# A change to a kernel

A Trainium2 kernel in Tile. Each change is traced through the code before it is run; then its result is given, and at the end why.

## The inputs

From the reference program:

~~~python
D_MODEL = 1024
BATCH = 1
SEQ = 1024
DEPTH = 1
DEC_BATCH = 8
DEC_SEQ = 8
PAST_LEN = 256
PAGE_SIZE = 128
GDN_HEADS = 4
GDN_DK = 128
GDN_DV = 128
GDN_QKV = GDN_HEADS * (2 * GDN_DK + GDN_DV)
CONV_W = 4
GDN_CHUNK = 64
NSA_HEADS = 8
NSA_KV_HEADS = 2
NSA_HD = 64
NSA_REP = NSA_HEADS // NSA_KV_HEADS
CMP_LEN = 32
CMP_STRIDE = 16
SEL_BLOCK = 64
N_SEL = 16
WINDOW = 512
Q_BLOCK = 128
SAMPLE_Q_BLOCK = 1
NSA_KV_W = 2 * NSA_KV_HEADS * NSA_HD
MIX_W = GDN_HEADS * GDN_DV + NSA_HEADS * NSA_HD
D_FF = (8 * D_MODEL + 3 * 256 - 1) // (3 * 256) * 256
IN_SIZES = (GDN_QKV, GDN_HEADS, GDN_HEADS, GDN_HEADS * GDN_DV,
            NSA_HEADS * NSA_HD, NSA_KV_W, NSA_KV_W, NSA_KV_W, 3 * NSA_HEADS)
IN_SPLITS = tuple(int(s) for s in np.cumsum(IN_SIZES)[:-1])
N_IN = sum(IN_SIZES)
NEG_INF = -1e30
FORCE_BONUS = 1e4
EPS = 1e-6
kernel_name = "hybrid_gdn_nsa_decode_step"
~~~

The reference program's inputs, by name, type and shape:

~~~text
x_prompt: float32 [1, 1024, 1024]
x_sample: float32 [8, 8, 1024]
cache_cmp_kv: float32 [1, 20, 128, 2, 2, 64]
cache_slc_kv: float32 [1, 20, 128, 2, 2, 64]
page_table: int32 [8, 2]
cache_win_kv: float32 [1, 8, 256, 2, 2, 64]
state_gdn: float32 [1, 8, 4, 128, 128]
state_conv: float32 [1, 8, 3, 1536]
norm_mix: float32 [1, 1024]
w_in: float32 [1, 1024, 3360]
conv_w: float32 [1, 4, 1536]
gdn_a_log: float32 [1, 4]
gdn_dt_bias: float32 [1, 4]
gdn_norm: float32 [1, 128]
nsa_cmp_w: float32 [1, 32, 2, 64, 64]
nsa_cmp_pe: float32 [1, 32, 2, 64]
nsa_norm: float32 [1, 64]
w_out: float32 [1, 1024, 1024]
norm_ffn: float32 [1, 1024]
w_ffn_in: float32 [1, 1024, 5632]
w_ffn_out: float32 [1, 2816, 1024]
norm_final: float32 [1024]
~~~

## The kernel

This version passes the check below. Parts that the changes do not touch are left out, as marked.

~~~python
from contextlib import ExitStack
import concourse.bass as bass
import concourse.tile as tile
from concourse import mybir
from concourse._compat import with_exitstack
from concourse.masks import make_identity
F32 = mybir.dt.float32
F32R = mybir.dt.float32r
I32 = mybir.dt.int32
BF16 = mybir.dt.bfloat16
AF = mybir.ActivationFunctionType
OP = mybir.AluOpType
PSUM = bass.MemoryType.PSUM
DRAM = bass.MemoryType.DRAM
D = 1024
# ... lines 16 to 31 left out
class Piece:
    def __init__(self, name, t0, nt, samples):
# ... lines 34 to 37 left out
        self.sub = self.n // k
        self.subs = [(i * self.sub, self.sub) for i in range(k)]
        self.tiles = [(t, i * 128, 128) for i, t in enumerate(range(t0, t0 + nt))]
        if samples:
            self.tiles.append((8, self.np, NS))
class Filler:
    def __init__(self):
        self.gens, self.left, self.on = [], 0.0, False
    def add(self, gen):
        self.gens.append(gen)
        return gen
    def run(self, us):
        self.left += us
        while self.left > 0 and self.gens:
            self._step()
        self.left = min(self.left, 0.0)
    def drain(self, gen=None):
        while self.gens and (gen is None or gen in self.gens):
            self._step()
    def _step(self):
        self.on = True
        try:
            self.left -= next(self.gens[0])
        except StopIteration:
            self.gens.pop(0)
        self.on = False
class TwoPools:
    EARLY = ("sc", "B", "D", "A", "ia", "ix", "ixT", "itmp", "xz", "egs", "E0", "kn0", "vb0", "am0", "aT0", "qd0")
    def __init__(self, early):
        self.early, self.late = early, None
    def tile(self, shape, dtype, name, tag=None, bufs=1):
        return (self.early if tag in self.EARLY else self.late).tile(shape, dtype, name=name, tag=tag or name, bufs=bufs)
# ... lines 70 to 73 left out
def hybrid_step(ctx, tc, I, O, NA=4):
    nc = tc.nc
    A = Piece("a", 0, NA, False)
    B = Piece("b", NA, 8 - NA, True)
# ... lines 78 to 81 left out
    wpool = ctx.enter_context(tc.tile_pool(name="wpool", bufs=1))
    small = ctx.enter_context(tc.tile_pool(name="small", bufs=1))
    psum = ctx.enter_context(tc.tile_pool(name="psum", bufs=1, space=PSUM))
    ctx.enter_context(nc.allow_low_precision("exact hi/lo parts of float32 operands"))
    ctx.enter_context(nc.allow_non_contiguous_dma("small strided loads"))
    fl = Filler()
    def mm(*a, **k):
        if fl.on:
# ... lines 90 to 94 left out
    fill = fl.run
# ... lines 96 to 109 left out
    def rsqrt(out, ss, scale, eps, n, tag="rs"):
        t = small.tile([128, 16], F32, name="rs_t", tag=tag, bufs=4)
# ... lines 112 to 147 left out
    def x_rows(t, c0=0, c1=D):
        if t < 8:
            return I["x_prompt"][0, t * 128:(t + 1) * 128, c0:c1]
        return I["x_sample"].rearrange("s t c -> (s t) c")[:, c0:c1]
    def sumsq(src, ss, m, width):
        scr = small.tile([128, width], F32, name="sq", tag=f"sq{width}", bufs=1)
        nc.scalar.activation(scr[0:m], src, AF.Square, accum_out=ss)
    def norm(xt, m, gb, out, dump, ss=None):
        if ss is None:
            ss = small.tile([128, 1], F32, name="n_ss", tag="n_ss", bufs=4)
            nc.scalar.activation(dump[0:m], xt[0:m], AF.Square, accum_out=ss[0:m])
        r = small.tile([128, 1], F32, name="n_r", tag="n_r", bufs=4)
# ... lines 160 to 162 left out
    def parts_T(out, m, hi, lo, c0, ps=pd, st=None):
        for q in range(2):
            if ps is pf:
# ... lines 166 to 171 left out
            split(hi[:, 4 * q:4 * q + 4, c0:c0 + m], lo[:, 4 * q:4 * q + 4, c0:c0 + m], v)
        if st is not None and m == NS:
            beside(st, hi[:, :, c0:c0 + m], lo[:, :, c0:c0 + m])
# ... lines 175 to 178 left out
    def make_hT(P, pool, xpool, dpool, tag, bufs):
# ... lines 180 to 183 left out
        for t, c0, m in P.tiles:
            xt = xpool.tile([128, D], F32, name="xt", tag=tag, bufs=bufs)
            nc.sync.dma_start(xt[0:m], x_rows(t))
            dump = dpool.tile([128, D], BF16, name="dump", tag="dump", bufs=1)
            norm(xt, m, gb0[0], xt, dump)
            ready.append((xt, m, hi, lo, c0, pf if P is B else pd, st))
            parts_T(*ready.pop(0))
        return hi, lo, st
    def right(name):
        return tc.alloc_tile_pool(name=name, bufs=1, side="right", reuse_waits="tile")
    hb, ha, hs = right("hb"), right("ha"), right("hs")
    gb0 = []
    x0 = tc.alloc_tile_pool(name="x0", bufs=1, reuse_waits="tile")
    def first_rows():
        hi = ha.tile([128, 8, A.n], F32R, name="hT", tag="hT", bufs=1)
        lo = ha.tile([128, 8, A.n], F32R, name="lT", tag="lT", bufs=1)
        xs = [x0.tile([128, D], F32, name="xt", tag=f"x{i}", bufs=1) for i in range(A.nt)]
        nc.sync.dma_start(xs[0], x_rows(A.t0))
# ... lines 202 to 206 left out
        for i in range(4):
            raws.append(load_raw([(I["w_in"][0, 256 * i:256 * i + 256, C_SLC:C_SLC + 256], 0)], 2, 256, "wt", x0, f"w{i}"))
            if i:
                nc.sync.dma_start(xs[i], x_rows(A.t0 + i))
        gb = small.tile([128, D], F32, name="gb", tag="gb", bufs=1)
        gb0.append(gb)
# ... lines 213 to 217 left out
        def norm_in(i):
            dump = x0.tile([128, D], BF16, name="dump", tag="dump", bufs=1)
            return norm(xs[i], 128, gb, xs[i], dump)
        def cols(i):
            parts_T(xs[i], 128, hi, lo, 128 * i, pm)
        def selection(i):
# ... lines 224 to 230 left out
            o = (A.t0 + i) * 128
# ... lines 232 to 249 left out
    after = tc.issue_after(last.ins if hasattr(last, "ins") else last)
# ... lines 251 to 323 left out
    for i in range(2):
        cw_row = small.tile([4, 768], F32, name="cw_row", tag="xn", bufs=2)
# ... lines 326 to 349 left out
    kvm = tc.alloc_tile_pool(name="kvm", bufs=1)
# ... lines 351 to 361 left out
    gg, dcs, eds, egs, bes = (kvm.tile([128, 9, 4], F32, name=n) for n in ("gg", "dcs", "eds", "egs", "bes"))
# ... lines 363 to 380 left out
    def in_proj(P, hT, pool, pool1):
        hi, lo, st_ = hT
        w_in = I["w_in"][0]
        def feature(c0, evac):
            w = [load_w([(w_in[512 * k:512 * k + 512, c0:c0 + 128], 0)], 4, 128, "wi") for k in range(2)]
            for s0, ns in P.subs:
                acc = pd()
                for k in range(8):
                    wh, wl = w[k // 4]
                    mm3(acc[:, 0:ns], wh[:, k % 4], wl[:, k % 4], hi[:, k, s0:s0 + ns], lo[:, k, s0:s0 + ns],
                        k == 0, k == 7)
                    if k == 7:
                        evac(s0, ns, acc)
                    yield pe_us(3 * ns)
        def token(parts, n, evac):
            w = [load_w([(w_in[256 * k:256 * k + 256, c0:c0 + m], c) for c0, m, c in parts], 2, n, "wt")
                 for k in range(4)]
            for t, c0, m in P.tiles:
                acc = pd()
                for k in range(8):
# ... lines 401 to 403 left out
                    else:
                        rows(acc, n, hi[:, k, c0:c0 + m], lo[:, k, c0:c0 + m], wh[:, k % 2], wl[:, k % 2],
                             k == 0, k == 7)
                    if k == 7:
# ... lines 408 to 412 left out
                        evac(t, c0, m, acc)
                    yield pe_us((2 if m == NS else 3) * n)
        def evac_small(t, c0, m, acc):
# ... lines 416 to 434 left out
        def part1():
            yield from token([(C_WIN, 256, 0), (C_NG, 24, 256), (C_BA, 8, 280)], 288, evac_small)
            nx = 3 + P.np + (11 * NSEQ if P.samples else 0)
            ny = nx - 3
            for f in range(12):
# ... lines 440 to 444 left out
                def evac(s0, ns, acc, xp=xp, xs=xs):
                    npr = min(ns, P.np - s0)
                    nc.scalar.activation(xp[:, 3 + s0:3 + s0 + npr], acc[:, 0:npr], AF.Copy)
# ... lines 448 to 450 left out
                yield from feature(C_QKV + 128 * f, evac)
# ... lines 452 to 460 left out
                th = xp[:, 0:ny]
                nc.scalar.activation(th, y, AF.Tanh)
                nc.vector.scalar_tensor_tensor(y, th, 1.0, y, op0=OP.add, op1=OP.mult)
# ... lines 464 to 469 left out
            for q in range(2):
                def evac(t, c0, m, acc, q=q):
                    th = pool1.tile([128, 256], F32, name="gth", tag="gth", bufs=2)
                    nc.scalar.activation(th[0:m], acc[0:m, 0:256], AF.Tanh, scale=0.5)
                    nc.vector.tensor_scalar(th[0:m], th[0:m], 0.5, 0.5, op0=OP.mult, op1=OP.add)
                    nc.vector.tensor_tensor(th[0:m], acc[0:m, 0:256], th[0:m], op=OP.mult)
                    nc.sync.dma_start(gs_d[row0(t):row0(t) + m, 256 * q:256 * q + 256], th[0:m])
                yield from token([(C_GATE + 256 * q, 256, 0)], 256, evac)
        def part2():
            if P is B:
                yield from token([(C_SLC, 256, 0)], 256, lambda t, c0, m, acc: kv_evac("s", t, m, acc))
            def cmp_evac(t, c0, m, acc):
# ... lines 482 to 486 left out
            yield from token([(C_CMP, 256, 0)], 256, cmp_evac)
            for f in range(4):
                qt = pool.tile([128, P.n], F32, name="qt", tag="y", bufs=2)
                def evac(s0, ns, acc, qt=qt, f=f):
                    nc.scalar.activation(qt[:, s0:s0 + ns], acc[:, 0:ns], AF.Copy, scale=qsc[:, f:f + 1])
                yield from feature(C_NQ + 128 * f, evac)
# ... lines 493 to 509 left out
    def token_scalars(P):
# ... lines 511 to 513 left out
        def tmp(w, name):
            return small.tile([128, 5, w], F32, name=name, tag=name, bufs=1)[:, 0:n]
# ... lines 516 to 539 left out
        nc.vector.tensor_tensor(gg[:, t0:t1], z, bc(nega[:, None, :], [128, n, 4]), op=OP.mult)
        for a, b, m, U, same in ((t0, min(t1, 8), 128, umr, bc(ones, [128, 128])), (8, t1, NS, um_sr, same_s)):
            if a < b:
                w = 4 * (b - a)
                p = pm(name="pdc")
                g = gg[0:m, a:b].rearrange("p t h -> p (t h)")
# ... lines 546 to 551 left out
                dT = small.tile([32, 128], F32, name="dT", tag="sq128", bufs=1)
# ... lines 553 to 573 left out
    def u4(pool, name, bufs=1, p=128, n=512, tag=None):
# ... lines 575 to 578 left out
    def gdn_G(gp, t, m):
# ... lines 580 to 582 left out
        for i in (1, 0, 2):
            x = gp.tile([128, 4, 128], F32, name="sc", tag="sc" if i else "B", bufs=2 if i else 1)
            nc.sync.dma_start(x[:, :, 0:m], sT_d[4 * i:4 * i + 4, :, row0(t):row0(t) + m].rearrange("f p t -> p f t"))
            sc.append(x)
# ... lines 587 to 595 left out
        pwT = u4(gp, "pwT", tag="A")
# ... lines 597 to 601 left out
        ss = small.tile([128, 8], F32, name="ss", tag="ss8", bufs=2)
        kn, vb = (u4(gp, n, tag=f"{n}{par}") for n in ("kn", "vb"))
        for i, (x, dst) in enumerate(((kr, kn), (qT, None), (vr, vb))):
# ... lines 605 to 611 left out
            if dst is not None:
                nc.scalar.activation(dst[0:m], p[0:m], AF.Copy)
        r = small.tile([128, 8], F32, name="r8", tag="r8", bufs=2)
        rsqrt(r[0:m], ss[0:m], 1.0, EPS, 8)
        br = small.tile([128, 8], F32, name="br", tag="br", bufs=2)
# ... lines 617 to 633 left out
        be = small.tile([128, 4], F32, name="be", tag="be", bufs=4)
        nc.vector.tensor_tensor(be[0:m], bes[0:m, t], br[0:m, 4:8], op=OP.mult)
        nc.vector.tensor_tensor(h4(vb, m), h4(vb, m), bc(br[0:m, 0:4, None], [m, 4, 128]), op=OP.mult)
        rq = small.tile([128, 8], F32, name="rq", tag="rq", bufs=4)
# ... lines 638 to 732 left out
    def gdn_out(gp, t, m, po, rq):
        gs = u4(gp, "gs", tag="gs")
        nc.sync.dma_start(gs[0:m], gs_d[row0(t):row0(t) + m])
        ss = small.tile([128, 4], F32, name="oss", tag="oss", bufs=2)
# ... lines 737 to 739 left out
        r = small.tile([128, 4], F32, name="orr", tag="orr", bufs=2)
        rsqrt(r[0:m], ss[0:m], 1.0 / 128, EPS, 4)
        nc.vector.tensor_tensor(r[0:m], r[0:m], rq[0:m, 0:4], op=OP.mult)
        on = u4(gp, "on", tag="nw")
# ... lines 744 to 783 left out
    def gdn_sample(gp, R, xz):
# ... lines 785 to 787 left out
        def state(s):
            x = gp.tile([128, 4, 128], F32, name="Ss", tag=("B", "E0", "E1")[s % 3])
# ... lines 790 to 800 left out
        wq = gp.tile([128, 4, NSEQ, 2, TS], F32, name="wq", tag="A", bufs=1)
# ... lines 802 to 824 left out
        vn = u4(gp, "vn", tag="A")
# ... lines 826 to 851 left out
    def gdn_start(pool, tiles):
        gp = TwoPools(pool)
        t, c0, m = tiles[0]
        R = gdn_G(gp, t, m)
        return gp, (R, gdn_blocks(gp, R))
    def gdn(name, tiles, start):
        nonlocal gz, Zf_s
        gp, before = start
# ... lines 860 to 872 left out
        for t, c0, m in tiles[1:]:
# ... lines 874 to 894 left out
    def compress_prompt(pool, n0, n):
        cwt = load_cmpw(pool, "cmpw")
        s0 = n0 // 8 * 8
        cmpT = pool.tile([128, 2, 8, 2, n0 + n + 1 - s0], F32, name="cmpT", tag="cmpT", bufs=1)
        for t in range(s0 // 8, (n0 + n + 1) // 8):
            st = pool.tile([128, 256], F32, name="cst", tag="cst", bufs=2)
            nc.sync.dma_start(st, kv_rows("c", t).rearrange("t c g d -> t (c g d)"))
            cmp_T(st, cmpT, 8 * t - s0)
# ... lines 903 to 910 left out
        compress(cwt, cmpT, n0 - s0, n, evac)
# ... lines 912 to 962 left out
    def pieces(nt, front):
        k = -(-(front + 128 * nt) // 512)
        out, c = [], 0
        for i in range(k):
            w = 128 * (nt // k + (1 if i >= k - nt % k else 0)) + (front if i == 0 else 0)
            out.append((c, w))
# ... lines 969 to 993 left out
    def attention(tiles, name, after=None):
        ap_ = tc.alloc_tile_pool(name="ap" + name, bufs=1, reuse_waits="tile")
        t_end = tiles[-1][0] + 1
        for g in range(2):
# ... lines 998 to 1007 left out
            for t, c0, m in tiles:
                attend(ap_, g, t, KV)
                if after is not None and (g, t) == EARLY_AT:
                    after()
        ap_.release()
    def attend(ap_, g, t, KV):
# ... lines 1014 to 1023 left out
        sums4 = small.tile([128, 4, 3], F32, name="sums", tag="sums", bufs=2)
        branches = [("s", 0, t + 1, ramp, 896 - 128 * t), ("w", w0 * 128, t + 1 - w0, wramp, 512 - 128 * (t - w0))]
        for hp in range(2):
            pt = {}
            for j in range(2):
# ... lines 1029 to 1031 left out
                mx = small.tile([128, 8], F32, name="mx", tag="mx", bufs=3)
# ... lines 1033 to 1061 left out
                nm = small.tile([128, 3], F32, name="nm", tag="nm", bufs=3)
                co = small.tile([128, 2], F32, name="co", tag="co", bufs=3)
# ... lines 1064 to 1079 left out
            for br, k0, nt, base, b0 in branches:
                for i in range(nt):
                    jobs.append((br, i, 128, KV[br][1][:, k0 // 128 + i].rearrange("p e d -> p (e d)")))
            acc = pacc()
            groups, i = [], 0
            while i < len(jobs):
                k = 2 if jobs[i][0] != "c" else 1
                groups.append(jobs[i:i + k])
# ... lines 1088 to 1095 left out
            for gi, two in enumerate(groups):
# ... lines 1097 to 1111 left out
                ready.append((gi, ph, pl))
# ... lines 1113 to 1128 left out
        f = small.tile([128, 4], F32, name="fsel", tag="fsel", bufs=2)
# ... lines 1130 to 1134 left out
    def nsa_out(pool, t, m, osb, h0, nh):
# ... lines 1136 to 1138 left out
        ss = small.tile([128, 8], F32, name="ss8", tag="ss8n", bufs=2)
        nc.vector.tensor_reduce(ss[0:m, 0:nh], sq[0:m].rearrange("p (h d) -> p h d", h=nh), axis=mybir.AxisListType.X,
                                op=OP.add)
        r = small.tile([128, 8], F32, name="r8n", tag="r8n", bufs=2)
# ... lines 1143 to 1147 left out
    def sample_attention(sp):
# ... lines 1149 to 1210 left out
        for a in range(4):
# ... lines 1212 to 1232 left out
                        nc.tensor.transpose(pk[:, 256 * s + 128 * i:256 * s + 128 * i + 128],
                                            kv[br, s, i][:, 0:128], ident)
                kT = sp.tile([128, 512], F32, name="skT", tag="skT", bufs=SB)
                nc.scalar.activation(kT, pk, AF.Copy)
                fill(0.6)
                p = pm(name="sps")
                for s in range(2):
                    nc.tensor.matmul(p[:, 0:256], qpad[:, 2 * a + s], kT[:, 256 * s:256 * s + 256],
                                     start=s == 0, stop=s == 1)
                for s in range(2):
                    nc.tensor.matmul(p[:, 256:320], qpad[:, 2 * a + s], KnT[br], start=s == 0, stop=s == 1)
                st = sp.tile([128, 384], F32, name="sst" + br, tag="sst" + br, bufs=SB)
                nc.gpsimd.memset(st[:, 320:384], 0.0)
                nc.vector.tensor_tensor_reduce(out=st[:, 0:256], in0=p[:, 0:256], in1=base if br == "s" else wbase,
                                               scale=1.0, scalar=NEG,
                                               op0=OP.add, op1=OP.max, accum_out=mx[:, 2 * bi:2 * bi + 1])
                nc.vector.tensor_tensor_reduce(out=st[:, 256:320], in0=p[:, 256:320],
                                               in1=nbase[:, a].rearrange("p s t -> p (s t)"), scale=1.0,
                                               scalar=mx[:, 2 * bi:2 * bi + 1], op0=OP.add, op1=OP.max,
                                               accum_out=mx[:, 2 * bi + 1:2 * bi + 2])
                sc[br] = (st, mx[:, 2 * bi + 1:2 * bi + 2], bi)
            fill(0.6)
            p = pm(name="sps")
            for s in range(2):
                nc.tensor.matmul(p[:, 0:128], qpad[:, 2 * a + s], ckT_s, start=s == 0, stop=s == 1)
            st = sp.tile([128, 128], F32, name="sstc", tag="sstc", bufs=SB)
            nc.vector.tensor_tensor_reduce(out=st, in0=p[:, 0:128], in1=cbase[:, a].rearrange("p s n -> p (s n)"),
                                           scale=1.0, scalar=NEG, op0=OP.add, op1=OP.max, accum_out=mx[:, 0:1])
            sc["c"] = (st, mx[:, 0:1], 0)
            for br in "csw":
                st, cur, bi = sc[br]
                nc.vector.tensor_tensor(nm[:, bi:bi + 1], cur, nslope, op=OP.mult)
                e = st if br == "c" else st[:, 0:320]
                nc.scalar.activation(e, e, AF.Exp, scale=slope, bias=nm[:, bi:bi + 1], accum_out=sums[:, bi:bi + 1])
            co = sp.tile([128, 3], F32, name="sco", tag="sco", bufs=SB)
            nc.vector.reciprocal(co, sums)
            nc.vector.tensor_tensor(co, co, gcol[:, a], op=OP.mult)
            pT = {}
            for br in "csw":
                st, cur, bi = sc[br]
                nc.vector.tensor_scalar(st, st, co[:, bi:bi + 1], None, op0=OP.mult)
                fill(0.8)
                pp = pm(name="spp")
                if br == "c":
                    nc.tensor.transpose(pp[:, 0:128], st, ident)
                    t_ = sp.tile([128, 128], F32, name="spTc", tag="spTc", bufs=SB)
                    nc.scalar.activation(t_, pp[:, 0:128], AF.Copy)
                else:
                    for i in range(3):
                        nc.tensor.transpose(pp[:, 128 * i:128 * i + 128], st[:, 128 * i:128 * i + 128], ident)
                    t_ = sp.tile([128, 384], F32, name="spT" + br, tag="spT" + br, bufs=SB)
                    nc.scalar.activation(t_[:, 0:256], pp[:, 0:256], AF.Copy)
                    nc.vector.tensor_copy(t_[:, 256:384], pp[:, 256:384])
                pT[br] = t_
            fill(0.8)
            for s in range(2):
                o = oacc[:, (2 * a + s) * 64:(2 * a + s) * 64 + 64]
                mms = [(cv_s, pT["c"][:, 64 * s:64 * s + 64])]
                for br in "sw":
                    for i in range(2):
                        mms.append((kv[br, s, i][:, 128:256], pT[br][:, 128 * i + 64 * s:128 * i + 64 * s + 64]))
                    mms.append((Vn[br][:, 128:256], pT[br][:, 256 + 64 * s:256 + 64 * s + 64]))
                for i, (l, r) in enumerate(mms):
                    nc.tensor.matmul(o, l, r, start=i == 0, stop=i == len(mms) - 1)
        oT = sp.tile([128, 8, NS], F32, name="soT", tag="soT", bufs=1)
        nc.scalar.activation(oT.rearrange("p h (s t) -> p h s t", t=TS),
                             oacc.rearrange("p (s h t) -> p h s t", s=NSEQ, h=8), AF.Copy)
        osb = sp.tile([128, 512], F32, name="sosb", tag="sosb", bufs=1)
        for g in range(2):
            po = pm(name="spo")
            for r in range(4):
                nc.tensor.transpose(po[0:NS, 64 * r:64 * r + 64], oT[64 * g:64 * g + 64, 4 * g + r],
                                    ident[64 * g:64 * g + 64, 64 * g:64 * g + 64])
            nc.scalar.activation(osb[0:NS, 256 * g:256 * g + 256], po[0:NS, 0:256], AF.Copy)
        nsa_out(sp, 8, NS, osb, 0, 8)
    def dense(P, side):
        n = P.n
        psd = pd
        def pool_(nm, sd=side):
            return tc.alloc_tile_pool(name=nm + P.name, bufs=1, side=sd, reuse_waits="tile")
# ... lines 1313 to 1319 stand in the diff
        for t, c0, m in P.tiles:
            for q in range(2):
                mt = (gp_ if P is A else lp_).tile([128, 512], F32, name="mt", tag="gh" if q else "gl", bufs=5 if P is A else 2)
                nc.sync.dma_start(mt[0:m], mix_d[row0(t):row0(t) + m, 512 * q:512 * q + 512])
                gcol = gdn_gcol if q == 0 else nsa_gcol
                pt = (psd if P is A else pf)(name="pt")
                for k in range(4):
                    tp(pt[:, k * m:k * m + m], mt[0:m, 128 * k:128 * k + 128],
                                        ident[0:m, 0:m])
                v = pt[:, 0:4 * m].rearrange("p (k m) -> p k m", k=4)
                h_ = mh[:, 4 * q:4 * q + 4, c0:c0 + m]
                l_ = ml[:, 4 * q:4 * q + 4, c0:c0 + m]
                nc.scalar.activation(h_, v, AF.Copy, scale=gcol)
                nc.vector.scalar_tensor_tensor(l_, v, gcol, h_.bitcast(F32), op0=OP.mult, op1=OP.subtract)
                if m == NS and q == 1:
                    beside(ms, mh[:, :, c0:c0 + m], ml[:, :, c0:c0 + m])
                yield pe_us(8 * m)
        x1 = {}
        def add_rows(t, m, cs, acc):
            n = cs.stop - cs.start
# ... lines 1340 to 1346 stand in the diff
            s1 = small.tile([128, 1], F32, name="f_s", tag="n_ss", bufs=4)
            nc.vector.tensor_reduce(s1[0:m], ss4[0:m, i, 0:n], axis=mybir.AxisListType.X, op=OP.add)
            return s1
        for t, c0, m in P.tiles:
            x1[t] = xp_.tile([128, D], F32, name=f"x1{t}", tag=f"x1{t}", bufs=1)
            nc.sync.dma_start(x1[t][0:m], x_rows(t))
        for q, kh in ((q, kh) for q in range(2) for kh in range(2)):
            cs = slice(512 * q, 512 * q + 512)
            w = [load_w([(I["w_out"][0, 128 * k:128 * k + 128, cs], 0)], 1, 512, "wo") for k in range(4 * kh, 4 * kh + 4)]
            for t, c0, m in P.tiles:
                acc = psd("acc_o")
                for i in range(4):
                    wh, wl = (x[:, 0] for x in w[i])
                    k = 4 * kh + i
                    if m == NS:
                        rows_s(acc, 512, ms[:, k], wh, wl, i == 0, i == 3)
                    else:
                        rows(acc, 512, mh[:, k, c0:c0 + m], ml[:, k, c0:c0 + m], wh, wl, i == 0, i == 3)
# ... lines 1365 to 1372 stand in the diff
        hl = mp_.tile([128, 8, n], F32R, name="hl", tag="ml", bufs=1)
        hs_ = mp_.tile([128, 8, 2 * NS], F32R, name="hs_", tag="ms", bufs=1) if P.samples else None
        def norms(c0_, c1_):
            for t, c0, m in P.tiles:
# ... lines 1377 to 1382 stand in the diff
            y = ys[i // 2][0:m, i % 2] if i < 4 else ys[1][0:m, 2]
            squares(t, m, i, q, cs, y[:, cs])
            if q == 0:
                return
            r = small.tile([128, 1], F32, name="f_r", tag="n_r", bufs=4)
            s1 = total(m, i, 2)
            rsqrt(r[0:m], s1[0:m], 1.0 / D, EPS, 1, "rsd")
            nc.vector.scalar_tensor_tensor(y, x1[t][0:m], r[0:m], gf[0:m], op0=OP.mult, op1=OP.mult)
            dst = O["y_p"][0, t * 128:(t + 1) * 128] if t < 8 else O["y_s"].rearrange("s t c -> (s t) c")
            nc.sync.dma_start(dst, y)
# ... lines 1393 to 1398 stand in the diff
            for f in range(f0, f0 + nf):
                gh = gp_.tile([128, n], F32R, name="gh", tag="gh", bufs=5)
                gl = gp_.tile([128, n], F32R, name="gl", tag="gl", bufs=5)
                gs = gp_.tile([128, 2 * NS], F32R, name="gs", tag="gs", bufs=5) if P.samples else None
                wg = [load_w([(w1[512 * k:512 * k + 512, 128 * f:128 * f + 128], 0)], 4, 128, "wg") for k in range(2)]
# ... lines 1404 to 1410 stand in the diff
                        acc = psd("acc_f")
                        for k in range(8):
                            wh, wl = w[k // 4]
                            mm3(acc[:, 0:ns], wh[:, k % 4], wl[:, k % 4], hh[:, k, s0:s0 + ns], hl[:, k, s0:s0 + ns],
                                k == 0, k == 7)
                            if k < 7:
                                yield pe_us(3 * ns)
                        ac.append(acc)
                        if w is wg:
                            yield pe_us(3 * ns)
                    th = gp_.tile([128, P.sub], F32, name="th", tag="th", bufs=2)[:, 0:ns]
                    nc.scalar.activation(th, ac[0][:, 0:ns], AF.Tanh, scale=0.5)
                    nc.vector.scalar_tensor_tensor(th, th, 1.0, ac[0][:, 0:ns], op0=OP.add, op1=OP.mult)
                    nc.vector.scalar_tensor_tensor(th, th, 0.5, ac[1][:, 0:ns], op0=OP.mult, op1=OP.mult)
                    split(gh[:, s0:s0 + ns], gl[:, s0:s0 + ns], th)
                    if P.samples and s0 + ns == n:
                        beside(gs, gh[:, P.np:n], gl[:, P.np:n])
                    yield pe_us(3 * ns)
                gts.append((gh, gl, gs))
            if final:
                gf = bcast_row(I["norm_final"], "gf", small, "gb")
                ys = [mp_.tile([128, k, D], F32, name="ys", tag=g, bufs=1) for k, g in ((2, "mh"), (3, "ml"))]
            def load(q):
# ... lines 1434 to 1439 stand in the diff
                t, c0, m = tile_
                cs = slice(512 * q, 512 * q + 512)
                if final:
                    w = ws[q]
                elif c0 == 0:
                    w = load(q)
                acc = psd("acc_d")
                for i in range(nf):
                    wh, wl = (x[:, 0] for x in w[i])
                    gh, gl, gs = gts[i]
                    if m == NS:
                        rows_s(acc, 512, gs, wh, wl, i == 0, i == nf - 1)
                    else:
                        rows(acc, 512, gh[:, c0:c0 + m], gl[:, c0:c0 + m], wh, wl, i == 0, i == nf - 1)
                    if i == nf - 1:
                        add_rows(t, m, cs, acc)
                        if final:
                            finish(t, m, c0 // 128, q, cs)
                    yield pe_us(1024 if m == NS else 1536)
        gp_.release()
        mp_.release()
        xp_.release()
        if P is B:
            lp_.release()
    def conv_states():
        pst = pd(name="pst")
        for i in range(2):
            srows = small.tile([24, 768], F32, name="srows", tag="xn", bufs=2)
            nc.sync.dma_start(srows, I["state_conv"][0, :, :, 768 * i:768 * i + 768].rearrange("s j c -> (s j) c"))
            for f in range(6):
                c = 24 * (6 * i + f)
                tp(pst[:, c:c + 24], srows[:, 128 * f:128 * f + 128], ident[0:24, 0:24])
        nc.vector.tensor_copy(stT, pst[:, 0:288].rearrange("p (f j) -> p f j", f=12))
    def conv_out(pool):
        for i in range(3):
            cno = pool.tile([27, 512], F32, name="cno", tag="y", bufs=2)
            p = pd(name="pcn")
            for f in range(4 * i, 4 * i + 4):
                tp(p[0:27, 128 * (f % 4):128 * (f % 4) + 128], cn[:, f], ident)
            nc.scalar.activation(cno, p[0:27], AF.Copy)
            c = slice(512 * i, 512 * i + 512)
            nc.sync.dma_start(O["conv_p"][0, 0, :, c], cno[0:3])
            nc.sync.dma_start(O["conv_s"][0, :, :, c].rearrange("s j c -> (s j) c"), cno[3:27])
    def with_pool(name, f, *a):
        pool = tc.alloc_tile_pool(name=name, bufs=1, reuse_waits="tile")
        f(pool, *a)
        pool.release()
    stT = consts.tile([128, 12, 24], F32, name="stT")
    pidx = page_index()
    a1, a2 = in_proj(A, hT, ha, hs)
    for _ in a1:
        pass
    fl.add(a2)
    hT = make_hT(B, hb, small, hs, "xn", 2)
    hs.release()
    with_pool("cpa", compress_sample)
    token_scalars(A)
    def project_b():
        ha.release()
        conv_states()
        ib = right("ib")
        b1, b2 = in_proj(B, hT, ib, ib)
        yield from b1
        def rest():
            conv_out(ib)
            for i, us in enumerate(b2):
                yield us
                if i == HOLD:
                    break
            def rest2():
                yield from b2
                ib.release()
# ... lines 1512 to 1518 stand in the diff
    with_pool("cpp", compress_prompt, 0, 8 * NA - 1)
    geb = tc.alloc_tile_pool(name="geb", bufs=1, reuse_waits="tile")
    start = []
    def start_b():
        fl.drain(pb)
        token_scalars(B)
        start.append(gdn_start(geb, B.tiles))
    attention(A.tiles, "a", start_b)
    fl.drain()
    fl.add(later[0])
    nc.gpsimd.dma_start(sm_d, gates[0:NS, 8])
    da = dense(A, "right")
    fl.add(da)
    gdn("b", B.tiles, start[0])
    nc.gpsimd.dma_start(O["gdn_p"][0, 0].rearrange("h k v -> k h v"), S[0])
    for s in range(NSEQ):
        nc.gpsimd.dma_start(O["win_s"][0, s, 0:248], I["cache_win"][0, s, 8:256])
    while len(fl.gens) > 1:
        fl._step()
# ... lines 1538 to 1544 stand in the diff
_INS = [("x_prompt", "x_prompt"), ("x_sample", "x_sample"), ("cache_cmp", "cache_cmp_kv"), ("cache_slc", "cache_slc_kv"),
        ("page_table", "page_table"), ("cache_win", "cache_win_kv"), ("state_gdn", "state_gdn"),
        ("state_conv", "state_conv"), ("norm_mix", "norm_mix"), ("w_in", "w_in"), ("conv_w", "conv_w"),
        ("gdn_a_log", "gdn_a_log"), ("gdn_dt_bias", "gdn_dt_bias"), ("gdn_norm", "gdn_norm"), ("cmp_w", "nsa_cmp_w"),
        ("cmp_pe", "nsa_cmp_pe"), ("nsa_norm", "nsa_norm"), ("w_out", "w_out"), ("norm_ffn", "norm_ffn"),
        ("w_ffn_in", "w_ffn_in"), ("w_ffn_out", "w_ffn_out"), ("norm_final", "norm_final")]
_OUTS = [("y_p", (1, 1024, 1024)), ("y_s", (8, 8, 1024)), ("cmp_p", (1, 1, 1024, 2, 2, 64)),
         ("cmp_s", (1, 8, 8, 2, 2, 64)), ("slc_p", (1, 1, 1024, 2, 2, 64)), ("slc_s", (1, 8, 8, 2, 2, 64)),
         ("win_p", (1, 1, 512, 2, 2, 64)), ("win_s", (1, 8, 256, 2, 2, 64)), ("gdn_p", (1, 1, 4, 128, 128)),
         ("gdn_s", (1, 8, 4, 128, 128)), ("conv_p", (1, 1, 3, 1536)), ("conv_s", (1, 8, 3, 1536))]
def kernel(**inputs):
    import numpy as _np
    import concourse.bacc as _bacc
    from concourse.bass_utils import run_bass_kernel_spmd as _run
    nc = _bacc.Bacc("TRN2", target_bir_lowering=False, num_devices=1)
    arrays, I, O = {}, {}, {}
    for short, name in _INS:
        a = _np.ascontiguousarray(inputs[name])
        arrays[f"in_{short}"] = a
        I[short] = nc.dram_tensor(f"in_{short}", a.shape, mybir.dt.from_np(a.dtype), kind="ExternalInput").ap()
    for short, shape in _OUTS:
        O[short] = nc.dram_tensor(f"out_{short}", shape, F32, kind="ExternalOutput").ap()
    with tile.TileContext(nc) as tc:
        hybrid_step(tc, I, O)
    r = _run(nc, [arrays], core_ids=[0])
    return tuple(r.results[0][f"out_{short}"] for short, _ in _OUTS)
~~~

## The check

Each version is built for the chip and then run in the instruction-level simulator with its race detector on. The run must end, and the outputs must be finite and agree with the reference within bounds. A version can fail by a data race, a semaphore race, a deadlock, NaN or inf, wrong values, a read of memory that it has not written, or a refusal by the build. The simulator fills memory that was never written with NaN and refuses most reads of bytes that still belong to an earlier tile. Tile gives a tile its slot at its first write; tiles of one tag take their slots in the order in which the code first writes them, while other ready work may be reordered; a deadlock over slots is found when the kernel is built.

## Change 1, to the kernel above

~~~diff
--- before.py
+++ after.py
@@ -1313,7 +1313,7 @@
         lp_ = small if P is A else pool_("ld")
         xp_ = pool_("x1")
         mp_ = pool_("mh")
-        gp_ = pool_("gg", "right")
+        gp_ = pool_("gg", "right") if P is A else None
         mh = mp_.tile([128, 8, n], F32R, name="mh", tag="mh", bufs=1)
         ml = mp_.tile([128, 8, n], F32R, name="ml", tag="ml", bufs=1)
         ms = mp_.tile([128, 8, 2 * NS], F32R, name="ms", tag="ms", bufs=1) if P.samples else None
@@ -1340,7 +1340,7 @@
             nc.vector.tensor_tensor(x1[t][0:m, cs], acc[0:m, 0:n], x1[t][0:m, cs], op=OP.add)
             if m == NS:
                 nc.vector.tensor_tensor(x1[t][0:m, cs], acc[m:2 * m, 0:n], x1[t][0:m, cs], op=OP.add)
-        ss4 = small.tile([128, 5, 4], F32, name="f_ss4", tag="f_ss4", bufs=1)
+        ss4 = small.tile([128, 5, 4], F32, name="f_ss4", tag="f_ss4" + P.name, bufs=1)
         def squares(t, m, i, q, cs, dump):
             nc.scalar.activation(dump, x1[t][0:m, cs], AF.Square, accum_out=ss4[0:m, i, q:q + 1])
         def total(m, i, n):
@@ -1365,8 +1365,8 @@
                     if i == 3:
                         add_rows(t, m, cs, acc)
                         if P is B and kh:
-                            th = gp_.tile([128, 2 * P.sub], BF16, name="th", tag="th", bufs=2)
-                            squares(t, m, c0 // 128, q, cs, th[0:m, 0:512])
+                            dump = lp_.tile([128, 512], BF16, name="dump", tag="dump", bufs=1)
+                            squares(t, m, c0 // 128, q, cs, dump[0:m])
                     yield pe_us(1024 if m == NS else 1536)
         gb = bcast_row(I["norm_ffn"], "gb", lp_, "gb")
         hh = mp_.tile([128, 8, n], F32R, name="hh", tag="mh", bufs=1)
@@ -1377,6 +1377,8 @@
                 if c0_ <= c0 < c1_:
                     xn = small.tile([128, D], F32, name="xn", tag="xn", bufs=2)
                     norm(x1[t], m, gb, xn, xn, total(m, c0 // 128, 2) if P is B else None)
+                    if P is B:
+                        fill(3.0)
                     parts_T(xn, m, hh, hl, c0, st=hs_)
                     yield pe_us(16 * m)
         def finish(t, m, i, q, cs):
@@ -1393,6 +1395,10 @@
         w1 = I["w_ffn_in"][0]
         w2 = I["w_ffn_out"][0]
         ys = None
+        if P is B:
+            yield from norms(0, P.sub)
+            fl.drain()
+            gp_ = pool_("gg", "right")
         for f0, nf in FF_CHUNKS:
             gts = []
             final = f0 + nf == NFF
@@ -1404,7 +1410,7 @@
                 wu = [load_w([(w1[512 * k:512 * k + 512, D_FF + 128 * f:D_FF + 128 * f + 128], 0)], 4, 128, "wu")
                       for k in range(2)]
                 for s0, ns in P.subs if f or P is B else ((0, 256), (256, P.n - 256)):
-                    if f == 0:
+                    if f == 0 and (P is A or s0):
                         yield from norms(-(-s0 // 128) * 128, s0 + ns)
                     ac = []
                     for w in (wg, wu):
@@ -1434,6 +1440,9 @@
                 r0 = 128 * f0
                 return [load_w([(w2[r0 + 128 * i:r0 + 128 * i + 128, 512 * q:512 * q + 512], 0)], 1, 512, "wd")
                         for i in range(nf)]
+            if final and P is A:
+                held.append(f0)
+                yield 0.0
             ws = [load(q) for q in range(2)] if final else None
             for q, tile_ in ([(q, x) for x in sorted(P.tiles, key=lambda x: x[2]) for q in range(2)] if final else
                              [(q, x) for q in range(2) for x in P.tiles]):
@@ -1512,7 +1521,7 @@
                 hb.release()
             later.append(rest2())
         fl.add(rest())
-    later = []
+    later, held = [], []
     pb = fl.add(project_b())
     gdn("a", A.tiles, gdn_start(tc.alloc_tile_pool(name="gea", bufs=1, reuse_waits="tile"), A.tiles))
     fl.drain(a2)
@@ -1538,7 +1547,8 @@
     with_pool("cpb", compress_prompt, 8 * NA - 1, 64 - 8 * NA)
     attention(B.tiles[:-1], "b")
     with_pool("sp", sample_attention)
-    fl.drain()
+    while not held:
+        fl._step()
     kvm.release()
     for _ in dense(B, "left"):
         pass
~~~

### Trace

1. The hunks in order:
   - `gp_` becomes None for B at the start.
   - `ss4` gets the tag `"f_ss4" + P.name` in `small`.
   - B's square dump moves from `gp_` tag `th` to a `[128, 512]` BF16 tile in `lp_`, tag `dump`.
   - B's `norms` calls `fill(3.0)` between `norm` and `parts_T`.
   - B runs `norms(0, P.sub)`, then `fl.drain()`, then allocates `gg` on the right.
   - The first-chunk `norms` call is skipped for B at `s0 == 0`.
   - A appends to `held` and yields 0.0 before its final chunk's loads.
   - `held` is created beside `later`.
   - The drain before `kvm.release()` becomes `while not held: fl._step()`.

2. `gp_` is None: does B touch it early? The `mt` tiles use `gp_ if P is A else lp_`, and the old `th` dump is now in `lp_`. `x1` tiles use `xp_`, and `mh`, `ml`, `hh`, `hl` use `mp_`. The next uses are `gh`, `gl`, `gs`, `th` inside `FF_CHUNKS`, after `gp_ = pool_("gg", "right")`. This closes for every printed line.

3. `ss4`: A's `finish` writes columns 0 and 1 through `squares` and reads them through `total`, in A's final chunk. B now writes its `ss4` in the `w_out` loop, before that chunk runs. With one shared tag and one buffer, B's first write would wait for A's last read. The names are "a" and "b", so the tags are `f_ss4a` and `f_ss4b`, 80 bytes each before padding. Every element B reads is written first: `ss4[0:m, i, 0:2]` gets q=0 and q=1 at `kh == 1`, and `total(m, c0 // 128, 2)` reads only those.

4. The dump: `dump[0:m]` is `[m, 512]`, and the activation source is `x1[t][0:m, cs]`, 512 wide. ScalarE writes BF16 into SBUF, which is legal. One buffer only orders five successive writes, and nothing reads the dump.

5. `held`: the queue holds `later[0]` and then `da`. `while len(fl.gens) > 1` leaves only `da`. A reaches `final` for its last chunk, appends, and yields 0.0, so `_step` subtracts 0. If a fill in sample attention already passed this point, `held` is non-empty and the loop runs no trip. If A even finished, `held` was set first. `next` is never called on an empty list.

6. Re-entry: is a generator entered while it is already running? `dense(B)` is iterated by the plain `for _ in dense(B, "left")`, so its `fill` steps only `da`. A never calls `fill`, because of `if P is B`. `project_b` and the rest are gone from the queue. No generator calls itself.

7. B's norms by hand. `P.n` is 576. Two sub-blocks of 288 fit a 512-column bank; the printed `evac` with `min(ns, P.np - s0)` agrees with a split. `norms(0, 288)` takes c0 = 0, 128, 256, so columns 0 to 383 are written before the matmuls on 0:288. At s0 = 288, `-(-288 // 128) * 128` is 384, and `norms(384, 576)` takes c0 = 384 and 512. Every tile is covered once. After the drain, `fill` adds 3.0, finds no generator, and is cut to 0.

8. Tags crossed by the two streams. When B fills, `xn` is live and `gb` sits in `lp_`. A is past all its own `norms`, so it needs no `xn`. A's `gf` is in `small` tag `gb`. B's `gf` comes in B's final chunk, after the drain, so A's reads precede it. `n_ss` and `n_r` have four buffers and each tile is consumed at once. A's `ys` reuses tags `mh` and `ml` of A's own pool, 8 KiB and 12 KiB against 16 KiB each, after A's FFN input matmuls.

9. PSUM: `parts_T` takes its default `pd` while A may hold a half-finished `acc_d`, also from `pd`. Could B's transposes wait for a slot that only later code frees? `fill` returns before `parts_T` takes its tiles, and each `parts_T` tile is evacuated by `split` inside that call. Past `held`, A holds at most one `acc` across a yield. With two slots, each B tile can use the remaining one, and A's next `acc` comes after both. One slot could still be freed by A's remaining matmuls, which need nothing from B, unless an order on the PE queue forbids it. The buffer count and the `fl.on` branch of `mm` are left out. A's accumulation is not cleared by B: live tiles do not share a bank, and the Trainium skill's page "PSUM — Partial Sum Buffer" confines a `first_mm` clear to the bank it writes.

10. Weights: B's `wo` loads run while A normally stands before `ws = [load(q) ...]`, with no `wd` tile alive. No fill occurs in the `w_out` loop, so its four weights are loaded and used without A in between. During B's norms no weight of B is pending, and B's `wg` follow the drain. If a fill passed `held` early, `wd` tiles would be alive beside `wo`; whether those share tags is not shown, as `load_w` is left out.

11. Pool order: A's `gg`, `mh`, `x1` are on the right; B's `ld`, `x1`, `mh` are on the left after `kvm.release()`. A's remaining lines read `gts`, `x1`, `ss4` and weights, nothing printed in `kvm`. `fl.drain()` releases A's three in stack order before B's right `gg` is allocated. B's final releases are in order on each side too.

12. Space with both alive. B left: `ld` is 8 KiB of `mt`, 4 of `gb`, 1 of dump; `x1` is 20; `mh` is 18 + 18 + 4. That is 73 KiB. A right: `x1` 16, `mh` 32, `gg` 20 plus `th` of at most 4, so about 72 KiB. The sum is about 145 KiB of the roughly 208 KiB usable that the skill's page "SBUF — State Buffer" gives. Left for `consts`, `wpool` and `small` are about 63 KiB. Their full size is left out. A's 72 KiB already stood beside `kvm` and the attention pools, so a large left side was already carried. No overflow is shown.

13. Forecast: no printed line breaks a dependency, a shape or a name. The riskiest new access is the `pd` use in B's `parts_T` amid A's open accumulation, closed by `fill` returning before the tiles are taken and by their immediate evacuation. Residual risks are the 145 KiB overlap (a refusal) and an unseen slot order (a deadlock). The version is expected to pass.

Verdict before the run: it passes the check (chance of passing: 75 in 100).

### Result

The version passed the check.

## Why change 1 passed

A near version deadlocked:

~~~text
DeadlockException: Deadlock detected!
Tile gf_20194 (needed by I-20195, InstDMACopy from kernel.py::177) is waiting for a slot of tag 'gb' of pool 'small' (bufs=1); all of that tag's slots are held by gf_15427.
Tile f_ss4_7706 (needed by I-16034, InstActivation from kernel.py::1345) is waiting for a slot of tag 'f_ss4' (without tag= or offset=, a tile's tag is its name) of pool 'small' (bufs=1); all of that tag's slots are held by f_ss4_15536.
Tile wgr_16467 (needed by I-16468, InstDMACopy from kernel.py::118) is waiting for a slot of tag 'wr' of pool 'wpool' (bufs=2); all of that tag's slots are held by wur_16338, wur_16344.
[cut]
~~~

From that version to this one:

~~~diff
--- before.py
+++ after.py
@@ -1341,5 +1341,5 @@
             if m == NS:
                 nc.vector.tensor_tensor(x1[t][0:m, cs], acc[m:2 * m, 0:n], x1[t][0:m, cs], op=OP.add)
-        ss4 = small.tile([128, 5, 4], F32, name="f_ss4", tag="f_ss4", bufs=1)
+        ss4 = small.tile([128, 5, 4], F32, name="f_ss4", tag="f_ss4" + P.name, bufs=1)
         def squares(t, m, i, q, cs, dump):
             nc.scalar.activation(dump, x1[t][0:m, cs], AF.Square, accum_out=ss4[0:m, i, q:q + 1])
~~~

The place most easily broken is `ss4`. A's `ss4` is made in `dense(A, "right")` before its `w_out` loop, but its first write is in `finish`, in A's final chunk, after `held.append(f0)`. B writes its own `ss4` earlier, in the `w_out` loop. By the stated rule of Tile, a slot goes at the first write, so under a shared tag B takes the only slot.

The near version shows this. `f_ss4_7706` waits at I-16034, an activation from the `squares` line, and `f_ss4_15536` holds the slot. The lower number fits A's tile, the higher B's.

B cannot free it. Its reads for c0 = 384 and 512 come after `fl.drain()`, which runs the rest of A. Their outputs use tag `n_ss`, likely queued behind A's `n_ss` tiles, and those need A's blocked squares. The message does not print this link. The wait on `gb` is likely a consequence, since A's `gf` cannot be released; the wait on `wr` likely is too, though its link is not shown.

Here `tag="f_ss4" + P.name` gives `f_ss4a` and `f_ss4b`, so A's first write waits for no tile of B. The deadlock was found at build, so it gave no program.

On a chip. No chip run of this version is shown, and a pass in the simulator leaves that open.

The trace in hindsight. The forecast was right. Step 3 decided it, with the wait reversed: "B's first write would wait for A's last read". B writes first and takes the slot; A's first write waits.
Step 4, "orders five successive writes": five tiles times two q give ten.
Step 7, "is cut to 0": `min(self.left, 0.0)` leaves a negative balance negative.
Step 10, "During B's norms no weight of B is pending": true of `norms(0, 288)` only; `norms(384, 576)` runs with `wg` and `wu` loaded.
Step 13 ranked PSUM as the main risk and overlooked the `ss4` order.
Steps 9, 10 and 12 rested on left-out buffer counts, `load_w` and pool sizes. The result settles the slot and space doubts for this build.

To carry over. When two generators are interleaved and share a one-buffer tag, order their tiles by first write, not by the `tile()` call, and check that the holder's last read does not come behind the waiter's work.
